# Conditioned block: gated recurrence, matrix-memory heads and routed experts, float32

A Trainium2 kernel in Tile, and a series of changes to it. Each change is traced through the code, then its result is given.

The kernel normalises and modulates x, projects it with w_in into a recurrent branch (XR, GR) and a four-head branch (QK, HR), projects both back with w_out, and routes tokens through experts in rounds. Weights stream through the `ring` chunks on SP; `split` makes high and low float32r parts in the five "ws" slots for PE. The generators in `side` and `sums` are advanced by `step()`, and `later`, which builds the remaining `ada` sections from `cz`, is advanced by `between()` and `fill()`, so small work is traced between the large matmuls. `manual_schedule` keeps SP and PE in the order of the code, while Tile orders the other engines by data and by slots. Scratch tiles share the eight "w2" slots, and PSUM has six "a" and two "b" slots.

## The inputs

The reference program's inputs, by name, type and shape:

~~~text
x: float32 [1, 256, 2048]
c: float32 [1, 2048]
w_ada: float32 [1, 2048, 12288]
b_ada: float32 [1, 12288]
w_in: float32 [1, 2048, 6152]
b_gates: float32 [1, 8]
conv_qk: float32 [1, 4, 2048]
mh_norm_g: float32 [1, 1024]
lru_conv_w: float32 [1, 4, 1024]
lru_conv_b: float32 [1, 1024]
w_lru_a: float32 [1, 8, 128, 128]
b_lru_a: float32 [1, 1024]
w_lru_x: float32 [1, 8, 128, 128]
b_lru_x: float32 [1, 1024]
lru_lambda: float32 [1, 1024]
lru_norm_g: float32 [1, 1024]
w_out: float32 [1, 2048, 2048]
w_group: float32 [1, 2048, 4]
b_group: float32 [1, 4]
w_router: float32 [1, 2048, 32]
b_router: float32 [1, 32]
w_e_gate: float32 [1, 32, 2048, 512]
w_e_up: float32 [1, 32, 2048, 512]
w_e_down: float32 [1, 32, 512, 2048]
final_g: float32 [2048]
~~~

## The kernel

This version passes the check below. Parts that the changes do not touch are left out, as marked.

~~~python
from collections import deque
import numpy as np
import concourse.bass as bass
import concourse.tile as tile
from concourse import mybir
from concourse.bass import ds
from concourse._compat import with_exitstack
F32 = mybir.dt.float32
F32R = mybir.dt.float32r
I32 = mybir.dt.int32
AF = mybir.ActivationFunctionType
OP = mybir.AluOpType
AX = mybir.AxisListType
D = 2048
S = 256
NE = 32
FE = 512
EPS = 1e-6
ROUNDS = [[(30, 2), (31, 2)]]
ROUNDS += [[(0, 3), (15, 1)], [(7, 2), (14, 2)], [(1, 3), (16, 1)], [(2, 3), (17, 1)], [(8, 2), (13, 2)],
           [(3, 3), (18, 1)], [(4, 3), (19, 1)], [(9, 2), (12, 2)], [(5, 3), (20, 1)], [(10, 2), (11, 2)],
           [(22, 1), (23, 1), (24, 1), (25, 1)], [(6, 3), (21, 1)]]
LAST = [26, 27, 28, 29]
OVER = [30, 31, 0, 1, 2, 3, 4]
NR = len(ROUNDS)
NB = 1 + 2 * len(OVER)
OVER_AFTER = 2
F1 = 3
MIDS = (5640,)
EARLY = (2,)
THR = 53
ORDER = [(n + i, kk) for n in (0, 2) for kk in range(4) for i in range(2)]
ON_DVE = {2: (), 4: (1, 3), 3: (1, 3), 5: ()}
PREFETCH = 4
C_ID, C_SEL, C_LT, C_ONE, C_MASK, C_IOTA, C_SLOT = 0, 128, 176, 304, 432, 688, 817
C_E32 = C_SLOT + NR
C_KEY = C_E32 + 32
C_P = C_KEY + 64
C_TAB = C_P + 1
C_R8 = C_TAB + 384
C_RB = C_R8 + 8
C_KC = C_RB + NR
C_B0 = C_KC + 2
NCONST = C_B0 + 2
# ... lines 45 to 83 left out
def block_kernel(ctx, tc, x, c, w_ada, b_ada, w_in, b_gates, vec_a, vec_b, w_lru_a, w_lru_x, w_out,
                 w_rt, b_rt, w_e_gate, w_e_up, w_e_down, const, out):
    nc = tc.nc
    V, A, G, PE, SP = nc.vector, nc.scalar, nc.gpsimd, nc.tensor, nc.sync
    sb = ctx.enter_context(tc.tile_pool(name="sb", bufs=1))
    psum = ctx.enter_context(tc.tile_pool(name="psum", bufs=1, space=bass.MemoryType.PSUM))
    ctx.enter_context(tc.manual_schedule(engines={mybir.EngineType.SP, mybir.EngineType.PE}))
    def pa(shape=(128, 512), name="pa"):
        return psum.tile(list(shape), F32, name=name, tag="a", bufs=6)
    def pb(shape=(128, 512), name="pb"):
        return psum.tile(list(shape), F32, name=name, tag="b", bufs=2)
    def w2(shape, name, dt=F32):
        return sb.tile(list(shape), dt, name=name, tag="w2", bufs=8)
    def st(shape, name, tag=None, bufs=1, dt=F32):
        return sb.tile(list(shape), dt, name=name, tag=tag or name, bufs=bufs)
    def small(shape, name):
        return st([128] + shape, name)
    def tcopy(o, i):
        V.tensor_copy(o, i)
    side = deque()
    sums = deque()
    def step():
        for q in (sums, side):
            if q:
                g = q.popleft()
                if next(g, "end") != "end":
                    q.append(g)
    def drain():
        while side or sums:
            step()
    ring = deque(st([128, 4, 512], f"ring{i}") for i in range(8))
    def chunk(src, cond=None):
        t = ring[0]
        ring.rotate(-1)
        if cond is None:
            SP.dma_start(t, src)
        else:
            SP.dma_start(t, src, cond=cond)
        return t
    cs = st([128, NCONST], "cs")
    c_sb = st([128, 16], "c_sb")
    X = st([128, 2, D], "X", "S1")
    SP.dma_start(c_sb, c.rearrange("(p k) -> p k", k=16))
    ident = cs[:, C_ID:C_ID + 128]
    ones = cs[:, C_ONE:C_ONE + 128]
    va = w2([128, 128], "va")
    vb = w2([32, 128], "vb")
    bg = st([128, 8], "bg")
    brt = st([128, 36], "brt")
    wg = st([128, 16, 8], "wg")
    wlru = st([128, 2, 8, 128], "wlru", "V8")
    wr = st([128, 16, 36], "wr")
    arow = {}
    def ada_start(sec):
        b = st([128, 512], "brow", bufs=2)
        V.memset(b, 0.0)
        A.dma_start(b[0:4, :], b_ada[sec * D:sec * D + D].rearrange("(a n) -> a n", a=4))
        arow[sec] = b
# ... lines 142 to 145 left out
    A.dma_start(vb, vec_b)
    A.dma_start(bg, b_gates.to_broadcast([128, 8]))
    A.dma_start(brt, b_rt.to_broadcast([128, 36]))
    epsc = st([128, 2], "epsc")
    V.memset(epsc[:, 0:1], EPS)
    V.memset(epsc[:, 1:2], 1e-30)
    eps = epsc[:, 0:1]
    th = st([128, 16], "th16")
    A.activation(th, c_sb, AF.Tanh, scale=0.5)
    V.scalar_tensor_tensor(th, th, 1.0, c_sb, op0=OP.add, op1=OP.mult)
    cz = st([128, 16, 36], "cz")
    V.memset(cz, 0.0)
    V.tensor_scalar(cz[:, :, 3], th, 0.5, None, op0=OP.mult)
    oz = cs[:, C_SEL + 8:C_SEL + 44]
    ada = st([128, 6, 16], "ada")
    adx = st([128, 2, 16], "adx")
    def ada_w(sec, n, kk):
        col = sec * D + n * 512
        return chunk(w_ada[:, col:col + 512].rearrange("(p k) n -> p k n", k=16)[:, kk * 4:kk * 4 + 4])
    def ada_now(sec, n, ps):
        for kk in range(4):
            w = ada_w(sec, n, kk)
            for j in range(4):
                PE.matmul(ps[32 * j:32 * j + 32], cz[:, kk * 4 + j, 3 - n:35 - n], w[:, j], start=kk == 0, stop=kk == 3)
            yield
    def ada_quarters(sec, n, ps):
        row = w2([128, 512], "row")
        V.tensor_tensor(row, ps, arow[sec], op=OP.add)
        yield
        pc = pb([128, 4])
        for j in range(4):
            js = slice(j * 128, j * 128 + 128)
            PE.matmul(pc[:, j:j + 1], row[:, js], cs[:, C_SEL + n:C_SEL + n + 1], start=True, stop=True)
        one = 1.0 if sec == 1 else 0.0
        V.tensor_scalar(ada[:, sec, n * 4:n * 4 + 4], pc, one, None, op0=OP.add)
    def ada_sum(sec, n, acc, ps):
        yield
        if acc is not None:
            PE.matmul(ps[0:32], oz[:, 3 - n:35 - n], acc, start=False, stop=True, skip_group_check=True)
        if n < 3:
            return
        row = w2([128, 512], "row")
        V.tensor_tensor(row, ps, arow[sec], op=OP.add)
        yield
        one = 1.0 if sec in (1, 4) else 0.0
        for o, perm in ((ada[:, sec], False),) + (((adx[:, sec - 3], True),) if sec in (3, 4) else ()):
            pc = pb([128, 4, 4])
            for j in range(4):
                PE.matmul(pc[:, :, j], row[:, j::4] if perm else row[:, j * 128:j * 128 + 128],
                          cs[:, C_SEL:C_SEL + 4], start=True, stop=True)
            V.tensor_scalar(o, pc.rearrange("p a b -> p (a b)"), one, None, op0=OP.add)
            yield
    def ada_later():
        for sec in (2, 4, 3, 5):
            ada_start(sec)
            ps = pa()
            accs = {}
            for n, kk in ORDER:
                if kk == 0 and n in ON_DVE[sec]:
                    accs[n] = st([128, 512], "acc", bufs=2)
                acc = accs.get(n)
                w = ada_w(sec, n, kk)
                for j in range(4):
                    k = kk * 4 + j
                    if acc is None:
                        PE.matmul(ps[32 * j:32 * j + 32], cz[:, k, 3 - n:35 - n], w[:, j], start=k < 4 and n == 0,
                                  stop=n == 2 and kk == 3 and 3 in ON_DVE[sec] or n == 3 and kk == 3)
                    elif k == 0:
                        V.tensor_scalar(acc, w[:, j], cz[:, k, 3:4], None, op0=OP.mult)
                    else:
                        V.scalar_tensor_tensor(acc, w[:, j], cz[:, k, 3:4], acc, op0=OP.mult, op1=OP.add)
                if kk == 3 and (acc is not None or n == 3):
                    sums.append(ada_sum(sec, n, acc, ps))
                yield
    later = ada_later()
    def bcast(cols, pool=pb):
        p = pool([128, 4, 128])
        for j in range(4):
            PE.transpose(p[:, j], cols[:, j:j + 1].to_broadcast([128, 128]), ident)
        return p.rearrange("p a b -> p (a b)")
    def rstd_of(ss, n, name):
        r = st(list(ss.shape), name)
        A.activation(r, ss, AF.Sqrt, scale=1.0 / n, bias=eps[:ss.shape[0]])
        V.reciprocal(r, r)
        return r
    ss1 = st([128, 2], "ss1")
    xT = st([128, 16, S], "xT", "S2")
    def load_x():
        for h in range(2):
            SP.dma_start(X[:, h], x[h * 128:(h + 1) * 128])
        for h in range(2):
            A.activation(xT[:, 8 * h:8 * h + 8].rearrange("p a b -> p (a b)"), X[:, h], AF.Square,
                         accum_out=ss1[:, h:h + 1])
        r1 = rstd_of(ss1, D, "r1")
        for h in range(2):
            V.tensor_scalar(X[:, h], X[:, h], r1[:, h:h + 1], None, op0=OP.mult)
    def x_transposed(k0):
        for k in range(k0, k0 + 4, 2):
            p = pb([128, 2, S])
            for i in range(2):
                for h in range(2):
                    PE.transpose(p[:, i, h * 128:h * 128 + 128], X[:, h, (k + i) * 128:(k + i + 1) * 128], ident)
            for i in range(2):
                A.activation(xT[:, k + i], p[:, i], AF.Copy, scale=ada[:, 1, k + i:k + i + 1])
    HH = st([128, 16, S], "HH", "S3", dt=F32R)
    HL = st([128, 16, S], "HL", "S4", dt=F32R)
    def modulate(n):
        for k in range(4 * n, 4 * n + 4):
            A.activation(HH[:, k], xT[:, k], AF.Identity, bias=ada[:, 0, k:k + 1])
            V.scalar_tensor_tensor(HL[:, k], xT[:, k], ada[:, 0, k:k + 1], HH[:, k], op0=OP.add, op1=OP.subtract)
    col = st([128, 160], "col")
    hb = st([128, 3, 8], "hb")
# ... lines 258 to 278 left out
    def vectors():
        p = pb([128, 160])
        PE.transpose(p[:, :128], va, ident)
        PE.transpose(p[:, 128:160], vb, ident[:32, :32])
        tcopy(col, p)
        V.tensor_scalar(hb[:, 0:2], col[:, 104:120], 0.5, None, op0=OP.mult)
        V.tensor_scalar(hb[:, 2], col[:, 136:144], 0.5, None, op0=OP.mult)
    def decay():
        log_sigmoid(ls4[:, 0], col[:, 120:128], "lsl")
        V.tensor_scalar(ls4[:, 0], ls4[:, 0], 4.0, None, op0=OP.mult)
        V.tensor_scalar(ls4[:, 1], ls4[:, 0], -1.0, None, op0=OP.mult)
        V.tensor_scalar(msel, ident[:4, :4, None].to_broadcast([4, 4, 128]), -1.0, None, op0=OP.mult)
    mx = st([4, S], "mx")
    gcols = st([128, 2, 2, 4], "gcols")
    def gates():
        wz = w2([128, 16, 32], "wz")
        V.memset(wz, 0.0)
        tcopy(wz[:, :, 0:8], wg)
        yield
        z = st([128, 2, 8], "gz")
        p = pb([128, S])
        for k in range(16):
            o = p[32 * (k % 4):32 * (k % 4) + 32]
            PE.matmul(o, wz[:, k], HH[:, k].bitcast(F32), start=k < 4, stop=False)
            PE.matmul(o, wz[:, k], HL[:, k].bitcast(F32), start=False, stop=k >= 12)
        zr = w2([128, S], "zr")
        tcopy(zr, p)
        yield
        p = pb([128, 2, 8])
        for h in range(2):
            PE.matmul(p[:, h], zr[:, h * 128:h * 128 + 128], cs[:, C_SEL:C_SEL + 8], start=True, stop=True)
        V.tensor_tensor(z, p, bg[:, None].to_broadcast([128, 2, 8]), op=OP.add)
        lf = st([128, 2, 4], "lf")
        log_sigmoid(lf, z[:, :, 4:8], "lsf")
        yield
        gl, fa, om = (w2([4, 2, S], n) for n in ("gl", "fa", "om"))
        for i, t in enumerate((z[:, :, 0:4], lf)):
            p = pb([4, S])
# ... lines 317 to 323 left out
        V.tensor_tensor(om[:, 1], fa[:, 0], mx, op=OP.add)
        A.activation(om[:, 1], om[:, 1], AF.Exp, scale=-1.0)
        yield
        p = pb([128, 2, 2, 4])
        for i, q in enumerate((fa, om)):
# ... lines 329 to 331 left out
    def split(s):
        ws = st([128, 2, 512], "ws", bufs=5, dt=F32R)
        A.activation(ws[:, 0], s, AF.Copy)
        V.tensor_tensor(ws[:, 1], s, ws[:, 0], op=OP.subtract)
        return ws[:, 0], ws[:, 1]
    def by_channel(ps, kk, col0, mid=None):
        w = chunk(w_in[kk * 512:kk * 512 + 512, col0:col0 + 512].rearrange("(k p) n -> p k n", p=128))
        for j in range(4):
# ... lines 340 to 343 left out
            for ch in range(4):
                o = ps[ch // 2][:, ch % 2]
                cc = slice(ch * 128, ch * 128 + 128)
                PE.matmul(o, wh[:, cc], HH[:, k], start=k == 0 and ch % 2 == 0, stop=False, skip_group_check=True)
                PE.matmul(o, wh[:, cc], HL[:, k], start=False, stop=False, skip_group_check=True)
                PE.matmul(o, wl[:, cc], HH[:, k], start=False, stop=k == 15, skip_group_check=True)
    def by_token(ps, w, AH, AL, ka, first, last, mid=None):
        for j in range(4):
            if mid and j == 2:
                mid()
            wh, wl = split(w[:, j])
            for h in range(2):
                t = slice(h * 128, h * 128 + 128)
                PE.matmul(ps[h], AH[:, ka + j, t], wh, start=first and j == 0, stop=False)
                PE.matmul(ps[h], AL[:, ka + j, t], wh, start=False, stop=False)
                PE.matmul(ps[h], AH[:, ka + j, t], wl, start=False, stop=last and j == 3)
    done = [0]
    def between():
        step()
        done[0] += 1
        for _ in range((done[0] < THR) + (done[0] < 37 and done[0] % 6 == 0)):
            next(later, None)
    def w_in_group(col0, evac):
        ps = [pa([128, 2, S]) for _ in range(2)]
        for kk in range(4):
            by_channel(ps, kk, col0, step if col0 in MIDS else None)
            between()
        for ch in range(4):
            evac(ch, ps[ch // 2][:, ch % 2])
    def conv(o, ps, w, bias):
        if bias is None:
            A.activation(o, ps, AF.Copy, scale=w(3))
        else:
            A.activation(o, ps, AF.Identity, scale=w(3), bias=bias)
        for tap in (2, 1, 0):
            s = 3 - tap
            V.scalar_tensor_tensor(o[:, s:], ps[:, :S - s], w(tap), o[:, s:], op0=OP.mult, op1=OP.add)
    def evac_xr(g):
        def f(ch, ps):
            n = g * 4 + ch
            conv(XR[:, n], ps, lambda tap: cw_r(tap, n), cb_r(n))
        return f
    def evac_gr(g):
        def f(ch, ps):
            n = g * 4 + ch
            t = w2([128, S], "t1")
            u = w2([128, S], "t2")
            A.activation(t, ps, AF.Square, scale=0.044715 ** 0.5)
            V.scalar_tensor_tensor(u, t, 1.0, ps, op0=OP.add, op1=OP.mult)
            A.activation(u, u, AF.Tanh, scale=0.7978845608028654)
            V.scalar_tensor_tensor(GR[:, n], u, 1.0, ps, op0=OP.add, op1=OP.mult)
        return f
    def lru(g):
        for m in range(2):
            ns = (4 * g + 2 * m, 4 * g + 2 * m + 1)
            pz = [pb([128, 2, S]) for _ in range(2)]
            for gi in range(2):
                for i, n in enumerate(ns):
                    PE.matmul(pz[gi][:, i], wlru[:, gi, n], XR[:, n], start=True, stop=True)
            tx, a, tt, a2 = (LT[:, m, i] for i in range(4))
            for i, n in enumerate(ns):
                A.activation(a2[:, i], pz[0][:, i], AF.Tanh, scale=0.5, bias=hb[:, 0, n:n + 1])
                A.activation(tx[:, i], pz[1][:, i], AF.Tanh, scale=0.5, bias=hb[:, 1, n:n + 1])
            for i, n in enumerate(ns):
                A.activation(a[:, i], a2[:, i], AF.Exp, scale=ls4[:, 0, n:n + 1], bias=ls4[:, 0, n:n + 1])
                A.activation(tt[:, i], a2[:, i], AF.Tanh, scale=ls4[:, 1, n:n + 1], bias=ls4[:, 1, n:n + 1])
            yield
        tx, a, tt, a2 = (LT[:, :, i].rearrange("p m b s -> p m (b s)") for i in range(4))
        A.activation(a2, a, AF.Square)
        V.scalar_tensor_tensor(tt, a2, 1.0, tt, op0=OP.add, op1=OP.mult)
        A.activation(tt, tt, AF.Sqrt, scale=0.0625, bias=epsc[:, 1:2])
        xr = XR[:, 4 * g:4 * g + 4].rearrange("p (m b) s -> p m (b s)", m=2)
        V.scalar_tensor_tensor(tx, tx, 1.0, xr, op0=OP.add, op1=OP.mult)
        V.tensor_tensor(tx, tx, tt, op=OP.mult)
        for n in range(4):
            V.tensor_tensor_scan(XR[:, 4 * g + n], LT[:, n // 2, 1, n % 2], LT[:, n // 2, 0, n % 2], 0.0,
                                 op0=OP.mult, op1=OP.add)
        yield
    def lru_norm():
        sq = []
        for pair in range(4):
            a = XR[:, 2 * pair:2 * pair + 2]
            V.tensor_tensor(a, a, GR[:, 2 * pair:2 * pair + 2], op=OP.mult)
            sq.append(w2([128, 512], "sq"))
            A.activation(sq[-1], a.rearrange("p a b -> p (a b)"), AF.Square)
        yield
        for pair in range(4):
            pq = pb()
            PE.matmul(pq, ones, sq[pair], start=True, stop=True)
            A.activation(sq[pair], pq, AF.Sqrt, scale=1.0 / 128, bias=eps)
        yield
        for pair in range(4):
            V.reciprocal(sq[pair], sq[pair])
            for i, n in enumerate((2 * pair, 2 * pair + 1)):
                V.scalar_tensor_tensor(GR[:, n], XR[:, n], lng(n), sq[pair][:, i * S:i * S + S], op0=OP.mult, op1=OP.mult)
            yield
    def evac_qk(which, g):
        def f(ch, ps):
            n = g * 4 + ch
            t = w2([128, S], "t1")
            u = w2([128, S], "t2")
            conv(t, ps, lambda tap: cw_qk(tap, which * 8 + n), None)
            A.activation(u, t, AF.Tanh, scale=0.5)
            V.scalar_tensor_tensor(QK[:, which, n], u, 1.0, t, op0=OP.add, op1=OP.mult)
        return f
    dn = st([128, 4, 8], "dn")
    PT = {}
    def scores(hd):
        mask = cs[:, C_MASK:C_MASK + 256]
        pm = pb([128, S])
        PE.matmul(pm, msel[:, hd], mx, start=True, stop=True)
        P = PT[hd] = w2([128, 384], "P")
        V.tensor_tensor(P[:, :256], pm, mask, op=OP.add)
        V.tensor_tensor(P[:, 256:], pm[:, 128:], mask[:, :128], op=OP.add)
        for h in range(2):
            r = P[:, :256] if h == 0 else P[:, 256:]
            A.activation(r, r, AF.Exp, bias=gcols[:, 0, h, hd:hd + 1])
        pS = pb([128, 384])
        for h in range(2):
            o = pS[:, :256] if h == 0 else pS[:, 256:]
            for d in range(2):
                PE.matmul(o, QK[:, 1, hd * 2 + d, h * 128:h * 128 + 128], QK[:, 0, hd * 2 + d, h * 128:],
                          start=d == 0, stop=d == 1)
        V.scalar_tensor_tensor(P, pS, 1.0 / 64, P, op0=OP.mult, op1=OP.mult)
        yield
    def values(hd):
        P = PT[hd]
        for t in range(2):
            po = pb([128, 257])
            for h in range(t + 1):
                lh = P[:, t * 128:t * 128 + 128] if h == 0 else P[:, 256:]
                PE.matmul(po, lh, va_aug[:, h, hd], start=h == 0, stop=h == t)
            i = hd * 2 + t
            tcopy(HR[:, t, hd], po[:, :256])
            tcopy(dn[:, 0, i:i + 1], po[:, 256:257])
            j = w2([128, 256], "tj")
            A.activation(j, HR[:, t, hd], AF.Square, accum_out=dn[:, 1, i:i + 1])
            tcopy(dn[:, 2, i:i + 1], gcols[:, 1, t, hd:hd + 1])
        yield
        if hd < 3:
            return
        V.tensor_scalar(dn[:, 3], dn[:, 0], -1.0, None, op0=OP.mult)
        V.tensor_tensor(dn[:, 0], dn[:, 0], dn[:, 3], op=OP.max)
        V.tensor_tensor(dn[:, 0], dn[:, 0], dn[:, 2], op=OP.max)
        V.reciprocal(dn[:, 0], dn[:, 0])
        V.tensor_tensor(dn[:, 1], dn[:, 1], dn[:, 0], op=OP.mult)
        V.tensor_tensor(dn[:, 1], dn[:, 1], dn[:, 0], op=OP.mult)
        A.activation(dn[:, 1], dn[:, 1], AF.Sqrt, scale=1.0 / 256, bias=eps)
        V.reciprocal(dn[:, 1], dn[:, 1])
        V.tensor_tensor(dn[:, 0], dn[:, 0], dn[:, 1], op=OP.mult)
        for i in range(8):
            V.tensor_scalar(HR[:, i % 2, i // 2], HR[:, i % 2, i // 2], dn[:, 0, i:i + 1], None, op0=OP.mult)
    def evac_o(g):
        def f(ch, ps):
            A.activation(TO[:, g * 4 + ch], ps, AF.Tanh, scale=0.5)
        return f
    def ym():
        for n in range(8):
            p = pb([128, S])
            for t in range(2):
                PE.transpose(p[:, t * 128:t * 128 + 128], HR[:, t, n // 2, (n % 2) * 128:(n % 2) * 128 + 128], ident)
            V.scalar_tensor_tensor(TO[:, n], TO[:, n], 1.0, p, op0=OP.add, op1=OP.mult)
            A.activation(YM[:, 0, n], TO[:, n], AF.Copy, scale=hb[:, 2, n:n + 1])
            V.scalar_tensor_tensor(YM[:, 1, n], TO[:, n], hb[:, 2, n:n + 1], YM[:, 0, n], op0=OP.mult,
                                   op1=OP.subtract)
            if n % 2:
                yield
    first = [(4104, evac_xr(0)), (4616, evac_xr(1)), (5128, evac_gr(0))]
    pss = [[pa([128, 2, S]) for _ in range(2)] for _ in first]
# ... lines 513 to 523 left out
    for kk in range(4):
        go = lambda i, mid=None: by_channel(pss[i], kk, first[i][0], mid)
        if kk == 3:
# ... lines 527 to 532 left out
            SP.dma_start(wg, w_in[:, 4096:4104].rearrange("(k p) n -> p k n", p=128))
            SP.dma_start(wr, w_rt.rearrange("(k p) n -> p k n", p=128))
            break
        pss1 = [pb() for _ in range(2)]
# ... lines 537 to 555 left out
        def mid():
            next(q0, None)
            modulate(kk + 1)
        if early:
            mid()
        else:
            go(2, mid)
    XG = st([128, 2, 8, S], "XG", "S1")
    XR, GR = XG[:, 0], XG[:, 1]
    LT = st([128, 2, 4, 2, S], "LT", "S2")
# ... lines 566 to 572 left out
    QK = st([128, 2, 8, S], "QK", "S2")
    for which in range(2):
        for g in range(2):
            w_in_group(which * 1024 + g * 512, evac_qk(which, g))
    drain()
    side += [scores(hd) for hd in range(4)]
# ... lines 579 to 589 left out
    HR = XR.rearrange("p (t h a) s -> p t h (a s)", t=2, h=4)
    drain()
    TO = st([128, 8, S], "TO", "S2")
# ... lines 593 to 595 left out
    YR = st([128, 2, 8, S], "YR", "S4", dt=F32R)
    for k in range(8):
        A.activation(YR[:, 0, k], GR[:, k], AF.Copy)
        V.tensor_tensor(YR[:, 1, k], GR[:, k], YR[:, 0, k], op=OP.subtract)
    YM = st([128, 2, 8, S], "YM", "S3", dt=F32R)
    drain()
# ... lines 602 to 606 left out
    def w_out_chunk(ps, n, kk):
        w = chunk(w_out[kk * 512:kk * 512 + 512, n * 512:n * 512 + 512].rearrange("(k p) n -> p k n", p=128))
        Y = YM if kk < 2 else YR
        by_token(ps, w, Y[:, 0], Y[:, 1], kk % 2 * 4, kk == 2, kk == 1, step)
        between()
    def gate_row(n):
        g1 = w2([128, 512], "g1")
        A.activation(g1, bcast(ada[:, 2, n * 4:n * 4 + 4]), AF.Copy)
        return g1
    def residual(ps, n, g1):
        ns = slice(n * 512, n * 512 + 512)
        for h in range(2):
            t = w2([128, 512], "t512")
            V.tensor_tensor(t, ps[h], g1, op=OP.mult)
            V.tensor_tensor(X1[:, h, ns], X1[:, h, ns], t, op=OP.add)
            A.activation(t, X1[:, h, ns], AF.Square, accum_out=ss2[:, h, n:n + 1])
    def router(n):
        yield
        xts = []
        for i in range(2):
            p = pb([128, 2, S])
            xt = w2([128, 2, S], "xt")
            k = n * 4 + i * 2
            for j in range(2):
                for h in range(2):
                    PE.transpose(p[:, j, h * 128:h * 128 + 128], X1[:, h, (k + j) * 128:(k + j + 1) * 128], ident)
            V.tensor_tensor(xt, p, ada[:, 4, k:k + 2, None].to_broadcast([128, 2, S]), op=OP.mult)
            xts.append(xt)
            yield
        for i in range(2):
            for j in range(2):
                k = n * 4 + i * 2 + j
                for h in range(2):
                    PE.matmul(plg[:, h], xts[i][:, j, h * 128:h * 128 + 128], wr[:, k], start=k == 0 and h == 0,
                              stop=k == 15, skip_group_check=True)
    def shift_logits():
        yield
        while sums:
            yield
        psh = pb([128, 36])
        for k in range(16):
            PE.matmul(psh, ada[:, 3, k:k + 1].to_broadcast([128, 128]), wr[:, k], start=k == 0, stop=k == 15)
        V.tensor_tensor(shw, psh, brt, op=OP.add)
        yield
    ps = [[pa() for _ in range(2)] for _ in range(2)]
    for kk in (2, 3):
        for n in range(2):
            w_out_chunk(ps[n], n, kk)
    drain()
    X1 = st([128, 2, D], "X1", "S2")
    for h in range(2):
        G.dma_start(X1[:, h], x[h * 128:(h + 1) * 128])
    for n in range(2):
        w_out_chunk(ps[n], n, 0)
        g1 = gate_row(n)
        w_out_chunk(ps[n], n, 1)
        residual(ps[n], n, g1)
        side.append(router(n))
    side.append(shift_logits())
    for n in (2, 3):
        ps = [pa() for _ in range(2)]
        for kk in (2, 3, 0):
            w_out_chunk(ps, n, kk)
        g1 = gate_row(n)
        w_out_chunk(ps, n, 1)
        if n == 3:
            drain()
        residual(ps, n, g1)
        if n == 2:
            side.append(router(n))
    def fill(n=1):
        for _ in range(n):
            step()
            next(later, None)
# ... lines 681 to 684 left out
    ssum = st([128, 2], "ssum")
    V.tensor_reduce(ssum, ss2, axis=AX.X, op=OP.add)
    r2 = rstd_of(ssum, D, "r2")
    for h in range(2):
        V.scalar_tensor_tensor(lg[:, h], plg[:, h], r2[:, h:h + 1], shw, op0=OP.mult, op1=OP.add)
    def bc(a, n):
        return a[:, :, None].to_broadcast([128, 2, n])
    rev = cs[:, None, C_R8:C_R8 + 8].to_broadcast([128, 2, 8])
    def first_max(hot, m, p, n, name):
        V.tensor_reduce(m, p, axis=AX.X, op=OP.max)
        q = small([2, n], name + "q")
        V.tensor_tensor(q, p, bc(m, n), op=OP.is_equal)
        V.tensor_tensor(q, q, rev[:, :, :n], op=OP.mult)
        i = small([2], name + "i")
        V.tensor_reduce(i, q, axis=AX.X, op=OP.max)
        V.tensor_tensor(hot, rev[:, :, :n], bc(i, n), op=OP.is_equal)
    def softmax(e, l, m, n, name):
        V.tensor_tensor(e, l, bc(m, n), op=OP.subtract)
        A.activation(e, e, AF.Exp)
        t = small([2], name + "s")
        V.tensor_reduce(t, e, axis=AX.X, op=OP.add)
        V.reciprocal(t, t)
        V.tensor_tensor(e, e, bc(t, n), op=OP.mult)
    hg = small([2, 4], "hg")
    gm = small([2], "gm")
    first_max(hg, gm, lg[:, :, 0:4], 4, "gf")
    le4 = small([2, 4, 8], "le4")
    hg4 = hg[:, :, :, None].to_broadcast([128, 2, 4, 8])
    V.tensor_tensor(le4, lg[:, :, 4:36].rearrange("p h (g e) -> p h g e", g=4), hg4, op=OP.mult)
    el, el2 = small([2, 8], "el"), small([2, 8], "el2")
    V.tensor_reduce(el, le4.rearrange("p h g e -> p h e g"), axis=AX.X, op=OP.add)
    h1, h2 = small([2, 8], "h1"), small([2, 8], "h2")
    m1, m2 = small([2], "m1"), small([2], "m2")
    first_max(h1, m1, el, 8, "e1")
    V.scalar_tensor_tensor(el2, h1, -1e30, el, op0=OP.mult, op1=OP.add)
    first_max(h2, m2, el2, 8, "e2")
    wt = small([2, 2], "wt")
    def choice_weights():
        gp, ep, t = small([2, 4], "gp"), small([2, 8], "ep"), small([2, 8], "ept")
        softmax(gp, lg[:, :, 0:4], gm, 4, "gs")
        softmax(ep, el, m1, 8, "es")
        pg, p1, p2, sw = (small([2], n) for n in ("pg", "p1", "p2", "sw"))
        V.tensor_reduce(pg, gp, axis=AX.X, op=OP.max)
        V.tensor_reduce(p1, ep, axis=AX.X, op=OP.max)
        V.tensor_tensor(t, ep, h2, op=OP.mult)
        V.tensor_reduce(p2, t, axis=AX.X, op=OP.add)
        V.tensor_tensor(sw, p1, p2, op=OP.add)
        V.reciprocal(sw, sw)
# ... lines 733 to 735 left out
    M = small([2, 2, 4, 8], "M")
    for i, hh in enumerate((h1, h2)):
        V.tensor_tensor(M[:, i], hg4, hh[:, :, None, :].to_broadcast([128, 2, 4, 8]), op=OP.mult)
    Mf = M.rearrange("p i h g e -> p i h (g e)")
    MS = small([2, 32], "MS")
    V.tensor_tensor(MS, Mf[:, 0], Mf[:, 1], op=OP.add)
    XN = st([128, 2, 4, 4, 128], "XN", "S1")
    def normed(kk):
        for h in range(2):
            s = X1[:, h, kk * 512:kk * 512 + 512].rearrange("t (p j) -> t j p", j=4)
            A.activation(XN[:, h, kk], s, AF.Copy, scale=r2[:, h:h + 1])
    def one_hot(posc, first=0):
        iota = cs[:, C_IOTA + first:C_IOTA + first + 128]
        one = w2([128, 2, 128], "one")
        two = st([128, 2, 128], "two", bufs=2)
        for h in range(2):
            V.tensor_scalar(one[:, h], iota, posc(0, h), None, op0=OP.is_equal)
            V.scalar_tensor_tensor(two[:, h], iota, posc(1, h), one[:, h], op0=OP.is_equal, op1=OP.add)
        return two
    def gather(which):
        XE = [st([128, 8, 128], f"XE{i}", "ws", bufs=5) for i in range(2)]
        for kk in range(4):
            p = pb([128, 4, 128])
            for j in range(4):
                for h in range(2):
                    PE.matmul(p[:, j], XN[:, h, kk, j], which[:, h], start=h == 0, stop=h == 1)
            for j in range(4):
                k = kk * 4 + j
                if j % 2:
                    A.activation(XE[k // 8][:, k % 8], p[:, j], AF.Identity, scale=adx[:, 1, k:k + 1],
                                 bias=adx[:, 0, k:k + 1])
                else:
                    V.tensor_scalar(XE[k // 8][:, k % 8], p[:, j], adx[:, 1, k:k + 1], adx[:, 0, k:k + 1],
                                    op0=OP.mult, op1=OP.add)
            yield XE
    for kk in range(4):
        normed(kk)
    pcnt = pb([128, 33], name="pcnt")
    for h in range(2):
        PE.matmul(pcnt[:, 0:32], ones, MS[:, h], start=h == 0, stop=h == 1)
    for h in range(2):
        PE.matmul(pcnt[:32, 32:33], MS[:, h], ones[:, 0:1], start=h == 0, stop=h == 1)
    ppre = pb([128, 2, 32])
    lt = cs[:, C_LT:C_LT + 128]
    PE.matmul(ppre[:, 0], lt, MS[:, 0], start=True, stop=True)
    PE.matmul(ppre[:, 1], lt, MS[:, 1], start=True, stop=False)
    PE.matmul(ppre[:, 1], ones, MS[:, 0], start=False, stop=True)
    cnt = small([33], "cnt")
    tcopy(cnt[:, 0:32], pcnt[:, 0:32])
    keyc = st([32, 1], "keyc")
    V.tensor_scalar(keyc, pcnt[:32, 32:33], cs[:32, C_KC:C_KC + 1], cs[:32, C_KC + 1:C_KC + 2], op0=OP.mult, op1=OP.add)
    key = small([32], "key")
    V.tensor_tensor(key, cnt[:, 0:32], cs[:, C_KEY:C_KEY + 32], op=OP.mult)
    V.tensor_tensor(key, key, cs[:, C_KEY + 32:C_KEY + 64], op=OP.add)
    cmp = st([32, 32], "cmp")
    V.tensor_scalar(cmp, key[:32], keyc, None, op0=OP.is_lt)
    pre = small([2, 32], "pre")
    tcopy(pre, ppre)
    pre0, posx, pos0 = small([2, 2], "pre0"), small([2, 2, 2], "posx"), small([2, 2], "pos0")
    V.tensor_tensor(pre0, pre[:, :, 0:2], cs[:, None, C_B0:C_B0 + 2].to_broadcast([128, 2, 2]), op=OP.add)
    V.scalar_tensor_tensor(pre0, pre[:, :, 0:2], 64.0, pre0, op0=OP.is_lt, op1=OP.mult)
    for i in range(2):
        V.tensor_tensor(posx[:, i], Mf[:, i, :, 0:2], pre0, op=OP.mult)
    V.tensor_reduce(pos0, posx, axis=AX.X, op=OP.add)
    gather0 = gather(one_hot(lambda i, h: pos0[:, i, h:h + 1], 1))
    prk = pb([32, 32])
    PE.matmul(prk, ones[:32, :32], cmp, start=True, stop=True)
    hot = st([32, 32], "hot")
    V.tensor_scalar(hot, prk, cs[:32, C_P:C_P + 1], None, op0=OP.is_equal)
    XE = next(gather0)
    ptab = pb([128, 3, 32])
    for i in range(3):
        PE.matmul(ptab[:, i], cs[:32, C_TAB + 128 * i:C_TAB + 128 * i + 128], hot, start=True, stop=True)
    tab = small([3, 32], "tab")
    tcopy(tab, ptab)
    posf = small([2, 32], "posf")
    tabb = lambda i: tab[:, i:i + 1].to_broadcast([128, 2, 32])
    V.tensor_tensor(posf, pre, tabb(1), op=OP.is_ge)
    V.tensor_tensor(posf, posf, tabb(2), op=OP.mult)
    V.tensor_tensor(posf, posf, pre, op=OP.add)
    V.tensor_tensor(posf, posf, tabb(0), op=OP.add)
    pm2 = small([2, 2, 32], "pm2")
    for i in range(2):
        V.tensor_tensor(pm2[:, i], Mf[:, i], posf, op=OP.mult)
    PW = small([2, 2, 2], "PW")
    V.tensor_reduce(PW[:, 0], pm2, axis=AX.X, op=OP.add)
    choice_weights()
    tcopy(PW[:, 1], wt)
    posr = small([4, NR], "posr")
    V.tensor_tensor(posr, PW[:, 0].rearrange("p i h -> p (i h)")[:, :, None].to_broadcast([128, 4, NR]),
                    cs[:, None, C_RB:C_RB + NR].to_broadcast([128, 4, NR]), op=OP.subtract)
# ... lines 827 to 829 left out
    def g2_rows(n):
        A.activation(g2[:, n * 512:n * 512 + 512], bcast(ada[:, 5, n * 4:n * 4 + 4]), AF.Copy)
# ... lines 832 to 852 left out
    def spread(slot, C):
        cw = w2([128, 2, S], "cw")
        w = st([128, 2], "sw_", bufs=2)
        for i in range(2):
            V.scalar_tensor_tensor(cw[:, i], rows[0][:, i], slot, rows[1][:, i], op0=OP.is_equal, op1=OP.mult,
                                   accum_out=w[:, i:i + 1])
        V.tensor_tensor(w[:, 0:1], w[:, 0:1], w[:, 1:2], op=OP.add)
        V.tensor_scalar(cw[:, 0], rows[0][:, 0], slot, None, op0=OP.is_equal)
        V.scalar_tensor_tensor(C, rows[0][:, 1], slot, cw[:, 0], op0=OP.is_equal, op1=OP.add)
        return C, w[:, 0:1]
    late = deque()
    def experts(members, XE, Cw, done=None, ahead=iter(()), before=iter(())):
        def prod(o, lhs, part, kk, first, last):
            ws = [(m[0], m[1], m[2](part, kk)) for m in members]
            for j in range(4):
                for c0, width, w in ws:
                    PE.matmul(o[c0:c0 + width], lhs(kk, j)[:, c0:c0 + width], w[:, j], start=first and j == 0,
                              stop=last and j == 3)
            while late:
                late.popleft()()
# ... lines 873 to 880 left out
            def f():
                for h in range(2):
                    pc = pa()
                    for q in range(2):
                        PE.matmul(pc, C[:, h * 128:h * 128 + 128], ys[q], start=q == 0, stop=q == 1)
                    V.tensor_tensor(X1[:, h, ns], X1[:, h, ns], pc, op=OP.add)
                    if done:
                        done(h, n)
# ... lines 889 to 913 left out
        def f(part, kk):
            if (part, kk) not in cache:
                if part == 2:
                    s = w_e_down[e].rearrange("a (f p) n -> p (a f) n", p=128)[:, :, kk * 512:kk * 512 + 512]
                else:
                    s = (w_e_gate, w_e_up)[part][e].rearrange("a (k p j) n -> p (a k) j n", p=128, j=4)[:, kk]
                count[0] += 1
                if count[0] in (3, 5):
                    more = st([128, 2, 4, 512], f"more{count[0]}", "S4" if count[0] == 3 else "S3")
                    ring.extendleft(more[:, i] for i in range(2))
                cache[part, kk] = chunk(s, cond)
            return cache[part, kk]
# ... lines 926 to 979 left out
    def finish(h, n):
        ns = slice(n * 512, n * 512 + 512)
        if h == 0:
            fg[n] = bcast(col[:, 144 + n * 4:148 + n * 4])
        j = w2([128, 512], "j3")
        A.activation(j, X1[:, h, ns], AF.Square, accum_out=ss3[:, h, n:n + 1])
        V.tensor_tensor(X1[:, h, ns], X1[:, h, ns], fg[n], op=OP.mult)
    def hot_of(r):
        return one_hot(lambda i, h: posr[:, i * 2 + h, r:r + 1])
    def spread_of(r):
        return spread(cs[:, C_SLOT + r:C_SLOT + r + 1], C2[:, r % 2])
# ... lines 991 to 1008 left out
    for r in range(NR):
# ... lines 1010 to 1016 left out
        XE = XE_next
# ... lines 1018 to 1060 left out
def kernel(**inputs):
# ... lines 1062 to 1065 left out
    for name, a in arrays_of(inputs).items():
        arrays[f"in_{name}_dram"] = a
        args.append(nc.dram_tensor(f"in_{name}_dram", a.shape, mybir.dt.from_np(a.dtype), kind="ExternalInput").ap())
    args.append(nc.dram_tensor("out_0_dram", (S, D), F32, kind="ExternalOutput").ap())
# ... lines 1070 to 1074 left out
~~~

## The check

Each version is built for the chip and then run in the instruction-level simulator with its race detector on. The run must end, and the outputs must be finite and agree with the reference within bounds. A version can fail by a data race (a PSUM bank conflict among them), a semaphore race, a deadlock, NaN or inf, wrong values, a read of memory that it has not written, or a refusal by the build. The simulator fills memory that was never written with NaN and refuses most reads of bytes that still belong to an earlier tile. Tile gives a tile its slot at its first write; tiles of one tag take their slots in the order in which the code first writes them, while other ready work may be reordered; a deadlock over slots is found when the kernel is built.

## Change 1, to the kernel above

~~~diff
--- before.py
+++ after.py
@@ -386,12 +386,7 @@
     def evac_gr(g):
         def f(ch, ps):
             n = g * 4 + ch
-            t = w2([128, S], "t1")
-            u = w2([128, S], "t2")
-            A.activation(t, ps, AF.Square, scale=0.044715 ** 0.5)
-            V.scalar_tensor_tensor(u, t, 1.0, ps, op0=OP.add, op1=OP.mult)
-            A.activation(u, u, AF.Tanh, scale=0.7978845608028654)
-            V.scalar_tensor_tensor(GR[:, n], u, 1.0, ps, op0=OP.add, op1=OP.mult)
+            A.activation(GR[:, n], ps, AF.Gelu_apprx_tanh)
         return f
     def lru(g):
         for m in range(2):
@@ -464,7 +459,7 @@
             for d in range(2):
                 PE.matmul(o, QK[:, 1, hd * 2 + d, h * 128:h * 128 + 128], QK[:, 0, hd * 2 + d, h * 128:],
                           start=d == 0, stop=d == 1)
-        V.scalar_tensor_tensor(P, pS, 1.0 / 64, P, op0=OP.mult, op1=OP.mult)
+        V.scalar_tensor_tensor(P, pS, 1.0 / 16, P, op0=OP.mult, op1=OP.mult)
         yield
     def values(hd):
         P = PT[hd]
~~~

The change has evac_gr write GR with a single Gelu_apprx_tanh activation instead of the four-step tanh form, and raises the scale that scores applies to pS from 1/64 to 1/16. Two things are to be checked: whether lru_norm yields the right GR given the factors XR and GR now carry, and whether HR after the dn normalisation agrees with the reference given QK's factors.

`Gelu_apprx_tanh` leaves gelu(ps) in GR, where `(u + 1) * ps` left twice that. In `lru`, `(tx + 1) * xr` is 2·sigmoid·xr and tt is sqrt(0.0625·(1 − a²)) = 0.25·sqrt(1 − a²), so XR carries 0.5. The product that `lru_norm` forms is therefore half the true one. The half stands in XR and, squared, in the mean under `AF.Sqrt` with `scale=1.0 / 128`, so the reciprocal removes it. Only `bias=eps` changes weight, from 1e-6 to 4e-6 on the true scale.

QK still holds `(u + 1) * t`, twice silu, so pS carries 4. Heads are 256 wide, the true scale is 1/16, and P becomes four times the true value. HR and `dn[:, 0]` both come from P through `va_aug`, so both carry 4.

With n = max(|d|, g), d from `dn[:, 0]` and g from `dn[:, 2]`, HR ends as HR / sqrt(mean(HR²) + EPS·n²). The 4 cancels; inside the EPS term alone g becomes g/4. Both normalisations absorb the factors.

Verdict: it passes the check.

Result: the version passed the check.

## Change 2, on top of change 1

~~~diff
--- before.py
+++ after.py
@@ -181,7 +181,10 @@
     def ada_sum(sec, n, acc, ps):
         yield
         if acc is not None:
-            PE.matmul(ps[0:32], oz[:, 3 - n:35 - n], acc, start=False, stop=True, skip_group_check=True)
+            for j in range(4):
+                js = slice(j * 128, j * 128 + 128)
+                PE.matmul(ps[32 * j:32 * j + 32, js], oz[:, 3 - n:35 - n], acc[:, js], start=False, stop=True,
+                          skip_group_check=True)
         if n < 3:
             return
         row = w2([128, 512], "row")
@@ -406,7 +409,7 @@
         tx, a, tt, a2 = (LT[:, :, i].rearrange("p m b s -> p m (b s)") for i in range(4))
         A.activation(a2, a, AF.Square)
         V.scalar_tensor_tensor(tt, a2, 1.0, tt, op0=OP.add, op1=OP.mult)
-        A.activation(tt, tt, AF.Sqrt, scale=0.0625, bias=epsc[:, 1:2])
+        A.activation(tt, tt, AF.Sqrt, scale=0.25, bias=epsc[:, 1:2])
         xr = XR[:, 4 * g:4 * g + 4].rearrange("p (m b) s -> p m (b s)", m=2)
         V.scalar_tensor_tensor(tx, tx, 1.0, xr, op0=OP.add, op1=OP.mult)
         V.tensor_tensor(tx, tx, tt, op=OP.mult)
@@ -436,10 +439,8 @@
         def f(ch, ps):
             n = g * 4 + ch
             t = w2([128, S], "t1")
-            u = w2([128, S], "t2")
             conv(t, ps, lambda tap: cw_qk(tap, which * 8 + n), None)
-            A.activation(u, t, AF.Tanh, scale=0.5)
-            V.scalar_tensor_tensor(QK[:, which, n], u, 1.0, t, op0=OP.add, op1=OP.mult)
+            A.activation(QK[:, which, n], t, AF.Silu)
         return f
     dn = st([128, 4, 8], "dn")
     PT = {}
@@ -638,9 +639,13 @@
         yield
         while sums:
             yield
+        t = w2([128, 16, 36], "shw16") if False else st([128, 16, 36], "cz")
+        V.tensor_tensor(t, wr, ada[:, 3, :, None].to_broadcast([128, 16, 36]), op=OP.mult)
+        u = small([36], "shu")
+        V.tensor_reduce(u, t.rearrange("p k n -> p n k"), axis=AX.X, op=OP.add)
+        yield
         psh = pb([128, 36])
-        for k in range(16):
-            PE.matmul(psh, ada[:, 3, k:k + 1].to_broadcast([128, 128]), wr[:, k], start=k == 0, stop=k == 15)
+        PE.matmul(psh, ones, u, start=True, stop=True)
         V.tensor_tensor(shw, psh, brt, op=OP.add)
         yield
     ps = [[pa() for _ in range(2)] for _ in range(2)]
~~~

The change splits the acc matmul of ada_sum into four column blocks, changes the Sqrt scale in lru, uses Silu for QK, and computes shift_logits by a Vector product, reduction and one ones matmul. Two things are to be checked: whether each acc column block reaches ada exactly once through the C_SEL sums, and whether every read of cz in ada_later precedes the new tile tagged "cz".

`oz[:, 3 - n:35 - n]` puts the sum of acc into row n of a 32-row block, so block j now adds columns 128j to 128j+127 to row 32j+n. The `cz` products of `ada_later` already lie in all four rows 32j+n, so C_SEL column n has to add all four. Each column of acc sits in exactly one of them and is counted once.

`st([128, 16, 36], "cz")` shares a one-slot tag with the original cz, which holds the slot until its last reader. `ada_later` has 4 × 16 = 64 steps, and `between` gives at most 52 + 6 = 58. Section 5 comes last and `ON_DVE[5]` is empty, so its last six steps are 24 PE matmuls on cz, left to `fill`, defined after the w_out loops. `shift_logits` is exhausted by the `drain()` under `if n == 3`; `while sums` does not wait for `later`.

The write of t waits for the slot; the slot waits for those 24 matmuls; PE, in code order, holds them behind `PE.matmul(psh, ones, u, ...)`; that waits for u, reduced from t. The circle closes at cz.

Verdict: it deadlocks.

Result: the version deadlocked.

~~~text
DeadlockException: Deadlock detected!
Tile cz_4545 (needed by I-4546, InstTensorTensor from kernel.py::643) is waiting for a slot of tag 'cz' (without tag= or offset=, a tile's tag is its name) of pool 'sb' (bufs=1); all of that tag's slots are held by cz_99.
Tile ws_4683 (needed by I-4684, InstActivation from kernel.py::337) is waiting for a slot of tag 'ws' (without tag= or offset=, a tile's tag is its name) of pool 'sb' (bufs=5); all of that tag's slots are held by ws_4614, ws_4623, ws_4640, ws_4649, ws_4674.
If the tiles on a line above must be live at the same time, raise bufs= for their tag or give some of them another tag.
  line 1070, in kernel: with tile.TileContext(nc) as tc:
~~~

## Change 3, to the kernel above

~~~diff
--- before.py
+++ after.py
@@ -181,7 +181,10 @@
     def ada_sum(sec, n, acc, ps):
         yield
         if acc is not None:
-            PE.matmul(ps[0:32], oz[:, 3 - n:35 - n], acc, start=False, stop=True, skip_group_check=True)
+            for j in range(4):
+                js = slice(j * 128, j * 128 + 128)
+                PE.matmul(ps[32 * j:32 * j + 32, js], oz[:, 3 - n:35 - n], acc[:, js], start=False, stop=True,
+                          skip_group_check=True)
         if n < 3:
             return
         row = w2([128, 512], "row")
@@ -441,10 +444,8 @@
         def f(ch, ps):
             n = g * 4 + ch
             t = w2([128, S], "t1")
-            u = w2([128, S], "t2")
             conv(t, ps, lambda tap: cw_qk(tap, which * 8 + n), None)
-            A.activation(u, t, AF.Tanh, scale=0.5)
-            V.scalar_tensor_tensor(QK[:, which, n], u, 1.0, t, op0=OP.add, op1=OP.mult)
+            A.activation(QK[:, which, n], t, AF.Silu)
         return f
     dn = st([128, 4, 8], "dn")
     PT = {}
~~~

The change splits the acc matmul of ada_sum into four, one per 32-partition group and column block of ps, and writes QK with one Silu activation. Two things are to be checked: whether the C_SEL matmuls add each block of acc into the right row of ada, and whether HR after the dn normalisation tolerates QK's new factor with 1/64 in scores.

For sections 4 and 3, `ON_DVE` sends n = 1 and 3 to acc. Before that, the n = 0, kk = 0 step issues one `start=True` matmul for each j into `ps[32 * j:32 * j + 32]` over all 512 columns. The Trainium skill's PSUM page says that such a matmul clears only its own bank and quadrants, so all four quadrants are written and the `start=False` blocks accumulate. Block j adds 128 columns of acc to row 32j+n. Products for k = kk*4+j already lie in row 32j+n, so C_SEL column n adds four rows, and each acc column stands in one of them. The strided `row[:, j::4]` sums the same rows.

QK is now silu, without the factor 2, so with 1/64 P is a quarter of the true value. HR and `dn[:, 0]` both carry that quarter. After the dn lines HR is HR / sqrt(mean(HR²) + EPS·n²), with n the larger of |`dn[:, 0]`| and `dn[:, 2]`. The quarter cancels; only in the EPS term does `dn[:, 2]` count four times. Outside that term HR keeps its value.

Verdict: it passes the check.

Result: the version passed the check.

## Change 4, on top of change 3

~~~diff
--- before.py
+++ after.py
@@ -414,7 +414,7 @@
         tx, a, tt, a2 = (LT[:, :, i].rearrange("p m b s -> p m (b s)") for i in range(4))
         A.activation(a2, a, AF.Square)
         V.scalar_tensor_tensor(tt, a2, 1.0, tt, op0=OP.add, op1=OP.mult)
-        A.activation(tt, tt, AF.Sqrt, scale=0.0625, bias=epsc[:, 1:2])
+        A.activation(tt, tt, AF.Sqrt, scale=0.25, bias=epsc[:, 1:2])
         xr = XR[:, 4 * g:4 * g + 4].rearrange("p (m b) s -> p m (b s)", m=2)
         V.scalar_tensor_tensor(tx, tx, 1.0, xr, op0=OP.add, op1=OP.mult)
         V.tensor_tensor(tx, tx, tt, op=OP.mult)
@@ -465,7 +465,7 @@
             for d in range(2):
                 PE.matmul(o, QK[:, 1, hd * 2 + d, h * 128:h * 128 + 128], QK[:, 0, hd * 2 + d, h * 128:],
                           start=d == 0, stop=d == 1)
-        V.scalar_tensor_tensor(P, pS, 1.0 / 64, P, op0=OP.mult, op1=OP.mult)
+        V.scalar_tensor_tensor(P, pS, 1.0 / 16, P, op0=OP.mult, op1=OP.mult)
         yield
     def values(hd):
         P = PT[hd]
@@ -644,9 +644,16 @@
         yield
         while sums:
             yield
+        u = small([2, 36], "shu")
+        for g in range(2):
+            t = w2([128, 8, 36], "sht")
+            gs = slice(8 * g, 8 * g + 8)
+            V.tensor_tensor(t, wr[:, gs], ada[:, 3, gs, None].to_broadcast([128, 8, 36]), op=OP.mult)
+            V.tensor_reduce(u[:, g], t.rearrange("p k n -> p n k"), axis=AX.X, op=OP.add)
+        yield
         psh = pb([128, 36])
-        for k in range(16):
-            PE.matmul(psh, ada[:, 3, k:k + 1].to_broadcast([128, 128]), wr[:, k], start=k == 0, stop=k == 15)
+        for g in range(2):
+            PE.matmul(psh, ones, u[:, g], start=g == 0, stop=g == 1)
         V.tensor_tensor(shw, psh, brt, op=OP.add)
         yield
     ps = [[pa() for _ in range(2)] for _ in range(2)]
~~~

The change raises the Sqrt scale in lru and the pS scale in scores, and forms the shift_logits product on Vector in two halves, summed over partitions by two ones matmuls. Two things are to be checked: whether lru_norm yields the right GR given the factors of XR and GR, and whether the "sht" tiles get w2 slots without a cyclic wait among tiles of that tag.

In `lru`, tt is now sqrt(0.25·(1 − a²)), half of sqrt(1 − a²), and `(tx + 1) * xr` brings 2, so XR is the true state. `evac_gr` writes `(u + 1) * ps`, twice gelu. The product in `lru_norm` is twice the true one; its mean square grows by 4 and the reciprocal root takes the 2 out again, leaving EPS at a quarter of its weight. With silu in QK, 1/16 is the plain 256-wide head scale.

Each "sht" tile has 8·36·4 = 1152 bytes per partition, within the 2048 of a [128, 512] w2 tile. Its only accessors are the `tensor_tensor` and the `tensor_reduce`, both on Vector, so no PE instruction holds its slot. The code passes `while sums` with no `ada_sum` suspended, so no "row" is open. `router(0)` ends in the four steps of n = 1, so one router is open at most, with two "xt", beside one "g1".

Three open tiles and two "sht" make five of eight slots. The sum over g, k and partitions through `ones` equals the sixteen matmuls, and no wait returns to itself.

Verdict: it passes the check.

Result: the version passed the check.

## Change 5, on top of change 1

~~~diff
--- before.py
+++ after.py
@@ -181,7 +181,10 @@
     def ada_sum(sec, n, acc, ps):
         yield
         if acc is not None:
-            PE.matmul(ps[0:32], oz[:, 3 - n:35 - n], acc, start=False, stop=True, skip_group_check=True)
+            for j in range(4):
+                js = slice(j * 128, j * 128 + 128)
+                PE.matmul(ps[32 * j:32 * j + 32, js], oz[:, 3 - n:35 - n], acc[:, js], start=False, stop=True,
+                          skip_group_check=True)
         if n < 3:
             return
         row = w2([128, 512], "row")
@@ -406,7 +409,7 @@
         tx, a, tt, a2 = (LT[:, :, i].rearrange("p m b s -> p m (b s)") for i in range(4))
         A.activation(a2, a, AF.Square)
         V.scalar_tensor_tensor(tt, a2, 1.0, tt, op0=OP.add, op1=OP.mult)
-        A.activation(tt, tt, AF.Sqrt, scale=0.0625, bias=epsc[:, 1:2])
+        A.activation(tt, tt, AF.Sqrt, scale=0.25, bias=epsc[:, 1:2])
         xr = XR[:, 4 * g:4 * g + 4].rearrange("p (m b) s -> p m (b s)", m=2)
         V.scalar_tensor_tensor(tx, tx, 1.0, xr, op0=OP.add, op1=OP.mult)
         V.tensor_tensor(tx, tx, tt, op=OP.mult)
@@ -436,10 +439,8 @@
         def f(ch, ps):
             n = g * 4 + ch
             t = w2([128, S], "t1")
-            u = w2([128, S], "t2")
             conv(t, ps, lambda tap: cw_qk(tap, which * 8 + n), None)
-            A.activation(u, t, AF.Tanh, scale=0.5)
-            V.scalar_tensor_tensor(QK[:, which, n], u, 1.0, t, op0=OP.add, op1=OP.mult)
+            A.activation(QK[:, which, n], t, AF.Silu)
         return f
     dn = st([128, 4, 8], "dn")
     PT = {}
~~~

The change splits the acc matmul of ada_sum into four column blocks, raises the Sqrt scale in lru to 0.25, and writes QK with one Silu activation. Two things are to be checked: whether each block accumulates onto written columns of ps and is counted once by the C_SEL matmuls, and whether the factors on XR, GR, QK and pS multiply out to the reference.

In a section with acc, the step (0, 0) issues four matmuls with `start=k < 4 and n == 0` true, one per group of 32 partitions, each over 512 columns. `ada_sum` for n = 1 is appended only after step (1, 3) and PE keeps code order, so all columns of all four groups are written when a block arrives. By the Trainium skill's PSUM page a matmul without the first flag then adds. Block j covers columns 128j to 128j+127 in row 32j+n. The `cz` products spread k = kk*4+j over the rows 32j+n, so C_SEL column n adds those four rows; the blocks are disjoint in columns and each is counted once.

In `lru`, tt is 0.5·sqrt(1 − a²) and `(tx + 1) * xr` carries 2, so XR carries 1. `Gelu_apprx_tanh` in the version it starts from gives GR the factor 1, so `lru_norm` squares the true product.

Silu gives QK the factor 1, and `1.0 / 16` is one over the root of the 256-wide head. P, the denominator and its comparison with `dn[:, 2]` all stand at the true scale.

Verdict: it passes the check.

Result: the version passed the check.

## Change 6, on top of change 3

~~~diff
--- before.py
+++ after.py
@@ -444,8 +444,10 @@
         def f(ch, ps):
             n = g * 4 + ch
             t = w2([128, S], "t1")
+            u = w2([128, S], "t2")
             conv(t, ps, lambda tap: cw_qk(tap, which * 8 + n), None)
-            A.activation(QK[:, which, n], t, AF.Silu)
+            A.activation(u, t, AF.Tanh, scale=0.5)
+            V.scalar_tensor_tensor(QK[:, which, n], u, 1.0, t, op0=OP.add, op1=OP.mult)
         return f
     dn = st([128, 4, 8], "dn")
     PT = {}
@@ -465,7 +467,7 @@
             for d in range(2):
                 PE.matmul(o, QK[:, 1, hd * 2 + d, h * 128:h * 128 + 128], QK[:, 0, hd * 2 + d, h * 128:],
                           start=d == 0, stop=d == 1)
-        V.scalar_tensor_tensor(P, pS, 1.0 / 64, P, op0=OP.mult, op1=OP.mult)
+        V.scalar_tensor_tensor(P, pS, 1.0 / 16, P, op0=OP.mult, op1=OP.mult)
         yield
     def values(hd):
         P = PT[hd]
@@ -644,9 +646,13 @@
         yield
         while sums:
             yield
+        t = w2([128, 16, 36], "shw16") if False else st([128, 16, 36], "cz")
+        V.tensor_tensor(t, wr, ada[:, 3, :, None].to_broadcast([128, 16, 36]), op=OP.mult)
+        u = small([36], "shu")
+        V.tensor_reduce(u, t.rearrange("p k n -> p n k"), axis=AX.X, op=OP.add)
+        yield
         psh = pb([128, 36])
-        for k in range(16):
-            PE.matmul(psh, ada[:, 3, k:k + 1].to_broadcast([128, 128]), wr[:, k], start=k == 0, stop=k == 15)
+        PE.matmul(psh, ones, u, start=True, stop=True)
         V.tensor_tensor(shw, psh, brt, op=OP.add)
         yield
     ps = [[pa() for _ in range(2)] for _ in range(2)]
~~~

The change restores the tanh form of QK, sets the pS scale in scores to 1/16, and computes shift_logits by a Vector product, reduction and one ones matmul. Two things are to be checked: whether HR after the dn normalisation agrees with the reference given QK's factors, and whether ada_later has finished with cz when the new tile tagged "cz" is first written.

QK is `(u + 1) * t`, twice silu, so pS carries 4 and `1.0 / 16` leaves P at four times the true value. HR and `dn[:, 0]` both take this 4 from P. The dn lines end in HR / sqrt(mean(HR²) + EPS·n²), where n is the larger of |`dn[:, 0]`| and `dn[:, 2]`; the 4 cancels outside the EPS term, so this place holds.

`ada_later` visits sections (2, 4, 3, 5), 16 steps each. `shift_logits` needs only section 3, and its `while sums` ends when no `ada_sum` is queued, though section 5 may be unfinished. `between` can advance `later` 52 times by THR and 6 times by the multiples of 6 up to 36: 58 of 64. At least six steps, 24 PE matmuls on cz, remain for `fill`, while the `drain()` at n == 3 has already emptied `side`.

Tag "cz" has one slot. The Vector product into t needs it; the old cz frees it only after those matmuls; they stand on PE behind `PE.matmul(psh, ones, u, ...)`; u needs t. No member of this circle can go first, so the build finds a deadlock.

Verdict: it deadlocks.

Result: the version deadlocked.

~~~text
DeadlockException: Deadlock detected!
Tile cz_4617 (needed by I-4618, InstTensorTensor from kernel.py::650) is waiting for a slot of tag 'cz' (without tag= or offset=, a tile's tag is its name) of pool 'sb' (bufs=1); all of that tag's slots are held by cz_99.
Tile ws_4755 (needed by I-4756, InstActivation from kernel.py::337) is waiting for a slot of tag 'ws' (without tag= or offset=, a tile's tag is its name) of pool 'sb' (bufs=5); all of that tag's slots are held by ws_4686, ws_4695, ws_4712, ws_4721, ws_4746.
If the tiles on a line above must be live at the same time, raise bufs= for their tag or give some of them another tag.
  line 1077, in kernel: with tile.TileContext(nc) as tc:
~~~

## Change 7, on top of change 4

~~~diff
--- before.py
+++ after.py
@@ -414,7 +414,7 @@
         tx, a, tt, a2 = (LT[:, :, i].rearrange("p m b s -> p m (b s)") for i in range(4))
         A.activation(a2, a, AF.Square)
         V.scalar_tensor_tensor(tt, a2, 1.0, tt, op0=OP.add, op1=OP.mult)
-        A.activation(tt, tt, AF.Sqrt, scale=0.25, bias=epsc[:, 1:2])
+        A.activation(tt, tt, AF.Sqrt, scale=0.0625, bias=epsc[:, 1:2])
         xr = XR[:, 4 * g:4 * g + 4].rearrange("p (m b) s -> p m (b s)", m=2)
         V.scalar_tensor_tensor(tx, tx, 1.0, xr, op0=OP.add, op1=OP.mult)
         V.tensor_tensor(tx, tx, tt, op=OP.mult)
@@ -444,8 +444,10 @@
         def f(ch, ps):
             n = g * 4 + ch
             t = w2([128, S], "t1")
+            u = w2([128, S], "t2")
             conv(t, ps, lambda tap: cw_qk(tap, which * 8 + n), None)
-            A.activation(QK[:, which, n], t, AF.Silu)
+            A.activation(u, t, AF.Tanh, scale=0.5)
+            V.scalar_tensor_tensor(QK[:, which, n], u, 1.0, t, op0=OP.add, op1=OP.mult)
         return f
     dn = st([128, 4, 8], "dn")
     PT = {}
@@ -465,7 +467,7 @@
             for d in range(2):
                 PE.matmul(o, QK[:, 1, hd * 2 + d, h * 128:h * 128 + 128], QK[:, 0, hd * 2 + d, h * 128:],
                           start=d == 0, stop=d == 1)
-        V.scalar_tensor_tensor(P, pS, 1.0 / 16, P, op0=OP.mult, op1=OP.mult)
+        V.scalar_tensor_tensor(P, pS, 1.0 / 64, P, op0=OP.mult, op1=OP.mult)
         yield
     def values(hd):
         P = PT[hd]
~~~

The change restores the 0.0625 Sqrt scale in lru, the tanh form of QK and the 1/64 scale in scores, keeping the four-block ada_sum and the two-half shift_logits. Two things are to be checked: whether the ada_sum blocks reach ada exactly once through the C_SEL matmuls, and whether the "sht" tiles find w2 slots whose earlier holders can be released.

Row n of each 32-row group is where `oz[:, 3 - n:35 - n]` drops the partition sum of acc, and block j writes only columns 128j to 128j+127 of group j. The matmuls of n = 0 have started every group over 512 columns, so `start=False` adds. The products for k = kk*4+j sit in row 32j+n, so C_SEL column n sums four rows; an acc column stands in one of them and reaches `ada` once.

The two "sht" tiles are written and reduced on Vector, with no PE reader. At that point `sums` is empty, so no "row" waits for a matmul that is still to be traced, and the `scores` and `values` tiles are finished before X1. Open are at most two "xt" of one router and one "g1": with both "sht", five of eight. Every other holder frees its slot by work traced earlier, including the restored "t2" of `evac_qk`.

The restored factors agree: XR carries 2·0.25 = 0.5 against GR's 2, and pS carries 4 against 1/64, which gives 1/16. Slots and values both hold.

Verdict: it passes the check.

Result: the version passed the check.
